# A change to a kernel

A Trainium2 kernel in raw Bass. Each change is traced through the code before it is run; then its result is given, and at the end why.

## The inputs

From the reference program:

~~~python
D_MODEL = 2048
BATCH = 1
SEQ = 256
DEPTH = 1
Q_BLOCK = 128
ROPE_THETA = 10000.0
NORM_EPS = 1e-6
MLA_HEADS = 8
MLA_NOPE_DIM = 128
MLA_ROPE_DIM = 64
MLA_V_DIM = 128
MLA_Q_LORA = 512
MLA_KV_LORA = 256
MLA_OUT = MLA_HEADS * MLA_V_DIM
DIFF_HEADS = 4
DIFF_HEAD_DIM = 128
DIFF_V_DIM = 2 * DIFF_HEAD_DIM
DIFF_W = DIFF_HEADS * 2 * DIFF_HEAD_DIM
DIFF_OUT = DIFF_HEADS * DIFF_V_DIM
MIX_WIDTH = MLA_OUT + DIFF_OUT
IN_SPLITS = (MLA_Q_LORA, MLA_KV_LORA, MLA_ROPE_DIM, DIFF_W, DIFF_W, DIFF_W)
IN_WIDTH = sum(IN_SPLITS)
MEM_TOKENS = 256
X_HEADS = 4
X_HEAD_DIM = 128
X_WIDTH = X_HEADS * X_HEAD_DIM
FFN_HIDDEN = int(math.ceil(8 * D_MODEL / 3 / 256) * 256)
PLE_DIM = 256
HEAD_DIM = 128
ATTN_HEADS = 8
RET_HEADS = 8
ATTN_WIDTH = ATTN_HEADS * HEAD_DIM
RET_WIDTH = RET_HEADS * HEAD_DIM
MIX_WIDTH_2 = ATTN_WIDTH + RET_WIDTH
IN_COLS = 3 * ATTN_WIDTH + 4 * RET_WIDTH
D_FF = -(-(8 * D_MODEL) // (3 * 256)) * 256
MOBA_BLOCK = 256
MOBA_TOPK = 3
MOBA_Q_CHUNK = 32
def setup_inputs(seed=0):
    out = dict(first_inputs(seed))
    for name, value in second_inputs(seed + 1).items():
        if name != "x":
            out[name + "_2"] = value
    return out
def setup_inputs(seed=0):
    import zlib
    import numpy as np
    out = dict(_drawn_inputs(seed))
    spreads = {}
    factors = {'g_q_lat': 8.0,
     'g_kv_lat': 8.0,
     'g_diff_sub': 3.783,
     'g_xattn': 8.0,
     'g_mem': 8.0,
     'g_ffn': 3.384,
     'q_norm_2': 8.0,
     'k_norm_2': 8.0,
     'g_ret_2': 2.997,
     'g_ple_2': 22.25,
     'b_ple_gate_2': 200.0}
    for name, (base, spread) in spreads.items():
        noise = np.random.default_rng([zlib.crc32(name.encode()), seed]).standard_normal(out[name].shape)
        drawn = base * np.exp(spread * noise) if base else spread * noise
        out[name] = __import__('jax').numpy.asarray(drawn.astype(out[name].dtype))
    for name, factor in factors.items():
        out[name] = (out[name] * factor).astype(out[name].dtype)
    return out
~~~

## The kernel

This version passes the check below. Parts that the changes do not touch are left out, as marked.

~~~python
from contextlib import ExitStack, contextmanager
import numpy as np
import concourse.bass as bass
from concourse import mybir
F32 = mybir.dt.float32
F32R = mybir.dt.float32r
I32 = mybir.dt.int32
ALU = mybir.AluOpType
ACT = mybir.ActivationFunctionType
AX = mybir.AxisListType
P = 128
T = 256
TT = T // P
D = 2048
KC = D // P
CB = 4
NB = CB * P
UK = 2
UE = UK * NB
RING = 4
# ... lines 21 to 27 left out
assert sum(GROUPS) * NB == HID and max(GROUPS) * CB <= KC
# ... lines 29 to 32 left out
BCOLS = CB * T
NBD = D // NB
# ... lines 35 to 40 left out
VN = sum(n for _, n in VECTORS)
# ... lines 42 to 54 left out
U_IN = (Q_LAT + 3 * 1024) // NB * (KC // UK) + U_KV
U_UQ = 3 * (Q_LAT // P // UK)
U_UKV = 4 * (KV_LAT // P // UK)
U_X = KC // UK
U_RES = D // NB * (KC // UK)
U_XO = D // NB * (CB // UK)
U_MLP = 2 * sum(GROUPS) * (KC // UK) + sum(D // NB * g * CB // UK for g in GROUPS)
# ... lines 62 to 69 stand in the diff
        self.fixed, self.per, self.turn = 0, 0, None
    def add(self, n=1):
        self.fixed += n
        return self.value()
    def value(self, back=0):
        if self.turn is None:
            return self.fixed - back
        return self.turn * self.per + (self.fixed - back)
# ... lines 78 to 81 left out
        for tally, per in counts.items():
            tally.turn, tally.per = turn, per
        yield turn
    for tally, per in counts.items():
# ... lines 86 to 105 left out
def nth(n, kinds):
    return sum(kind in kinds for kind, _ in JOBS[:n + 1])
# ... lines 108 to 112 left out
def two_blocks(nc: bass.Bass, stream, mem_in, mem_tok, x_in, x_tok, p_in, decay_in, vectors, rows_in,
               head_rows, consts, tables, positions, out):
    with ExitStack() as ctx:
        def sb(name, shape, dt=F32):
            return ctx.enter_context(nc.sbuf_tensor(name, shape, dt))
        def sem(name):
            return ctx.enter_context(nc.semaphore(name))
        raw = sb("raw", [P, RING, UE])
        w_hi = sb("w_hi", [P, RING, UE], F32R)
        w_lo = sb("w_lo", [P, RING, UE], F32R)
# ... lines 123 to 128 left out
        tmp_a = sb("tmp_a", [P, BCOLS])
        tmp_b = sb("tmp_b", [P, BCOLS])
# ... lines 131 to 146 left out
        acc = ctx.enter_context(nc.psum_tensor("acc", [P, 2, BCOLS], F32))
        pt = ctx.enter_context(nc.psum_tensor("pt", [P, 2, 2 * T], F32))
        po = ctx.enter_context(nc.psum_tensor("po", [P, 2, 2 * T], F32))
        raw_landed = [sem(f"raw_landed{i}") for i in range(RING)]
# ... lines 151 to 158 left out
        vec_landed = sem("vec_landed")
        con_landed = sem("con_landed")
        gains_landed = sem("gains_landed")
        tab_landed = sem("tab_landed")
        ones_ready = sem("ones_ready")
        out_stored = sem("out_stored")
        w_hi_ready = sem("w_hi_ready")
        first_half_ready = sem("first_half_ready")
        first_half_landed = sem("first_half_landed")
        raw_read = sem("raw_read")
        w_used = sem("w_used")
        block_taken = sem("block_taken")
        block_turned = sem("block_turned")
        hidden_turned = sem("hidden_turned")
        x_turned = sem("x_turned")
        rows_turned = sem("rows_turned")
        kept_turned = sem("kept_turned")
        final_ready = sem("final_ready")
        mean_ready = sem("mean_ready")
        rows_ready = sem("rows_ready")
        squares_ready = sem("squares_ready")
# ... lines 180 to 211 left out
        def x_of(b):
            return x[:, :].rearrange("p (t d) -> p t d", t=TT)[:, :, b * NB:(b + 1) * NB]
        def tile_of(t, i):
            return t[:, i * NB:(i + 1) * NB]
        def by_tile(ap):
            return ap.rearrange("p (t n) -> p t n", t=TT)
        def row_of(first, b):
            row = heads[:, first * T + b * NB:first * T + (b + 1) * NB]
            return row.rearrange("p (o n) -> p o n", o=1).broadcast_to([P, TT, NB])
# ... lines 221 to 231 left out
        def scores_of(n):
            kind, h = JOBS[n]
            at = 0 if kind == "diff" else n % 2 * 2 * T
            return acc[:, slot_of(n), at:at + (4 if kind in WIDE else 2) * T]
        def probs_of(n):
            kind, h = JOBS[n]
            if kind == "diff":
                return (tmp_b, tmp_d)[n % 2]
            if kind == "cross":
                return (tmp_a, tmp_b)[h // 2][:, h % 2 * 2 * T:(h % 2 + 1) * 2 * T]
# ... lines 242 to 257 left out
        NU = KC // UK
# ... lines 259 to 262 left out
        SINES = slice(2 * TT * N_FREQ, 4 * TT * N_FREQ)
        block = ctx.enter_context(nc.Block())
        @block.sync
        def _(sp):
# ... lines 267 to 275 left out
            sp.dma_start(raw[:, 0, 0:NB], first_unit[:, 0:NB]).then_inc(first_half_landed, 16)
            load_mem(1)
            sp.dma_start(raw[:, 0, NB:], first_unit[:, NB:]).then_inc(raw_landed[0], 16)
# ... lines 279 to 283 left out
            for r in range(RING, 2 * RING):
                sp.wait_ge(raw_read, r - RING + 1)
                load(r, r - RING)
                if r % 2:
                    load_mem(4 + (r - RING) // 2)
            with sp.Fori(1, UNITS // RING - 1) as i:
                for s in range(RING):
                    sp.wait_ge(raw_read, i * RING + (s + 1))
                    load(i * RING + (RING + s), s)
            for r in range(UNITS // RING * RING, UNITS):
                sp.wait_ge(raw_read, r - RING + 1)
                load(r, r % RING)
            for b in range(NBD - 1):
                sp.wait_ge(out_ready, b + 1)
                sp.dma_start(out.rearrange("p (t d) -> p t d", t=TT)[:, :, b * NB:(b + 1) * NB], x_of(b))\
                    .then_inc(out_stored, 16)
            for t in range(TT):
                sp.wait_ge(out_ready, NBD + t)
                sp.dma_start(out[:, (t + 1) * D - NB:(t + 1) * D], x[:, (t + 1) * D - NB:(t + 1) * D])\
                    .then_inc(out_stored, 16)
            sp.wait_ge(out_stored, 16 * (NBD - 1 + TT))
        @block.gpsimd
        def _(pool):
# ... lines 307 to 310 left out
            for b in range(NBD):
                pool.wait_ge(raw_read, 2 * (b + 1))
                pool.dma_start(block_of(heads, X_IN // CB + b), block_of(x_in, b)).then_inc(x_landed[b], 16)
            pool.wait_ge(raw_read, 2 * (NBD + 2))
            pool.dma_start(x[:, :], x_tok).then_inc(x_tok_landed, 16)
            pool.dma_start(gain_rows[:, :], head_rows.broadcast_to([P, 2 * P])).then_inc(gains_landed, 16)
            half = KC // 2 * T
            for part in range(2):
                pool.wait_ge(squares_ready, NBD + part * (2 + NBD // 2))
                pool.dma_start(x[:, half:], mem_tok[:, part * half:(part + 1) * half]).then_inc(mem_tok_landed, 16)
# ... lines 321 to 327 left out
            pool.wait_ge(head_split, MLA_H + X_H)
            load_row(G_ROW, ROWS.index("g_final"), final_landed)
            for half in range(2):
                pool.wait_ge(scores_done, N_MOBA + 4 * (half + 1))
                for i, first in enumerate((AQ, AK)):
                    pool.dma_start(chunks(heads, first + half * CB), block_of(decay_in, 2 * i + half))                        .then_inc(decay_landed[half], 16)
            pool.wait_ge(head_split, nth(len(JOBS), SPLIT))
            pool.dma_start(tab[:, 0:2 * T], p_in).then_inc(p_landed, 16)
            load_row(B_ROW, ROWS.index("b_ple_gate_2"), bias_landed)
        @block.tensor
        def _(pe):
            units, blocks, operands, evicts, rotated = (Tally() for _ in range(5))
            job = [0]
            norm, mix = (norm_hi, norm_lo), (mix_hi, mix_lo)
            def one_block(n_units, act, k0=0, token_major=False, need=None, mid=None, width=NB, per=UK,
                          part=None, back=0, halves=False):
                mids = mid or {}
                act_hi, act_lo = act
                part = part or range(n_units)
                if part[0] == 0:
                    blocks.add()
                    if blocks.fixed > 2:
                        pe.wait_ge(block_taken, blocks.value(2))
                    last_scored = [n for n in SCORED if SCORED[n] == blocks.fixed - 1]
                    if last_scored:
                        scores_read(last_scored[-1])
                slot = (blocks.fixed - 1 - back) % 2
                for ki in part:
                    units.add()
                    s = (units.fixed - 1) % RING
                    def passes(pairs, first, kks=range(min(per, KC - ki * per))):
                        for c in range(TT if token_major else CB):
                            for kk in kks:
                                k = k0 + ki * per + kk
                                clear = first and ki == 0 and kk == 0 and (token_major or c % 2 == 0)
                                for i, (w, a) in enumerate(pairs):
                                    if token_major:
                                        last = pe.matmul(acc[:, slot, c * NB:c * NB + width],
                                                         a[:, k * T + c * P:k * T + (c + 1) * P],
                                                         w[:, s, kk * width:(kk + 1) * width], start=clear and i == 0,
                                                         stop=ki == n_units - 1, skip_group_check=True)
                                    else:
                                        last = pe.matmul(acc[:, slot, c * T:(c + 1) * T],
                                                         w[:, s, kk * NB + c * P:kk * NB + (c + 1) * P],
                                                         a[:, k * T:(k + 1) * T], start=clear and i == 0,
                                                         stop=ki == n_units - 1, skip_group_check=True)
                        return last
                    if halves and ki == 0:
                        pe.wait_ge(first_half_ready, 1)
                        pe.wait_ge(operand_ready, 1)
                        passes(((w_hi, act_hi), (w_hi, act_lo)), True, (0,))
                    pe.wait_ge(w_hi_ready, units.value())
                    if need:
                        pe.wait_ge(*need(ki))
                    passes(((w_hi, act_hi), (w_hi, act_lo)), True, *([(1,)] if halves and ki == 0 else []))
                    pe.wait_ge(raw_read, units.value())
                    last = passes(((w_lo, act_hi),), False)
                    last.then_inc(w_used, 1)
                    if ki in mids:
                        mids[ki]()
            def last_units(act):
                act_hi, act_lo = act
                slot, first = (blocks.fixed - 1) % 2, units.fixed
                for t in range(TT):
                    for u in range(2):
                        s = (first + u) % RING
                        if t == 0:
                            units.add()
                            pe.wait_ge(w_hi_ready, units.value())
                            pe.wait_ge(raw_read, units.value())
                        for kk in range(UK):
                            k = (NU - 2 + u) * UK + kk
                            for w, a in ((w_hi, act_hi), (w_hi, act_lo), (w_lo, act_hi)):
                                last = pe.matmul(acc[:, slot, t * NB:(t + 1) * NB],
                                                 a[:, k * T + t * P:k * T + (t + 1) * P],
                                                 w[:, s, kk * NB:(kk + 1) * NB], start=False, stop=u == 1,
                                                 skip_group_check=True)
# ... lines 405 to 418 left out
            def turns_read():
                if operands.fixed:
                    pe.wait_ge(operand_ready, operands.value())
                if evicts.fixed:
                    pe.wait_ge(heads_ready, evicts.fixed)
            def turn(src, ready=None, n=CB, split=True, kept=False):
                pe.wait_ge(*(ready or (block_taken, blocks.value(1))))
# ... lines 426 to 432 left out
                operands.add(int(split))
                evicts.add(int(kept))
            def of_block(block):
                return lambda c, t: block[:, t * NB + c * P:t * NB + (c + 1) * P]
# ... lines 437 to 440 left out
            def turn_rotated():
                turn(of_block(tmp_a), (rope_ready, rotated.add()), split=False, kept=True)
            def turn_diff(half):
                def src(c, t):
                    at = (DQ + 4 * half + c // 2 * 2) * T + t * 2 * P + c % 2 * P
                    return heads[:, at:at + P]
                turn(src, (kept_scaled, half + 1))
            def operand_need(base):
                return lambda ki: (operand_ready, base + ki * UK // CB + 1)
            def residual(n_units, act, need=None, first=None, turned=turn_x, first_need=None):
                for b in range(NBD):
                    mid = {TURN_AT: turned(b - 1)} if 0 < b < NBD - 1 else first
                    one_block(n_units, act, token_major=True, need=need if b else first_need or need, mid=mid)
            def output(need, mids):
                early, late = range(NU // 2), range(NU // 2, NU)
                one_block(NU, mix, token_major=True, mid=mids, part=early)
                one_block(NU, mix, token_major=True, mid={ki - 4: mids[ki] for ki in mids if ki >= 4}, part=early)
                one_block(NU, mix, token_major=True, need=need, part=late, back=1)
                one_block(NU, mix, token_major=True, part=late)
                for b in range(2, NBD):
                    one_block(NU, mix, token_major=True)
                operands.add(3)
            def two_in_parts(n_units, act, cuts, need):
# ... lines 464 to 474 stand in the diff
                    base = operands.fixed
                    with turns(pe, n - 1, {units: 2 * NU, blocks: 2, operands: 1}):
                        one_block(NU, norm, token_major=True)
                        one_block(NU, norm, token_major=True)
                        operands.add()
                    down = operand_need(base)
                    nd = n * CB // UK
                    if n < CB:
                        two_in_parts(nd, mix, DOWN_CUTS, down)
                    for b in range(2 if n < CB else 0, NBD):
                        one_block(nd, mix, token_major=True, need=down)
                    operands.add()
                    if g == len(GROUPS) - 1:
                        operands.add(NBD - 1)
            def scores(n):
                kind, h = JOBS[n]
                dst = scores_of(n)
                if n in SCORED:
                    assert SCORED[n] == blocks.fixed
                    pe.wait_ge(block_taken, blocks.fixed - 1)
                    pe.wait_ge(heads_ready, evicts.fixed)
# ... lines 496 to 502 left out
                if kind == "ret":
                    for kk in range(TT):
                        last = pe.matmul(dst[:, kk * (T + P):(kk + 1) * T],
                                         heads[:, (RK + h) * T + kk * P:(RK + h) * T + (kk + 1) * P],
                                         heads[:, (RQ + h) * T + kk * P:(RQ + h + 1) * T],
                                         start=kk == 0, stop=True, skip_group_check=True)
                    last.then_inc(scores_done, 1)
                    return
                for comp in range(2 if kind == "diff" else 1):
                    parts = {"diff": [(heads, DQ + 2 * h + comp, DK + 2 * h + comp)],
                             "cross": [(heads, XQ + h, XK_T + h)], "moba": [(heads, AQ + h, AK + h)]}[kind]
                    for t in range(TT):
                        width = (t + 1) * P if kind == "moba" else T
                        for i, (src, q, k) in enumerate(parts):
                            at = (comp * TT + t) * T
                            last = pe.matmul(dst[:, at:at + width], src[:, q * T + t * P:q * T + (t + 1) * P],
                                             heads[:, k * T:k * T + width], start=t == 0 and i == 0,
                                             stop=i == len(parts) - 1, skip_group_check=True)
                last.then_inc(scores_done, 1)
            def latent_scores(n):
                assert SCORED[n] == SCORED[n + 1] == blocks.fixed
                pe.wait_ge(block_taken, blocks.fixed - 1)
                pe.wait_ge(heads_ready, evicts.fixed)
                if n:
                    scores_read(n - 1)
                for h in (n, n + 1):
                    for t in range(TT):
                        pe.matmul(scores_of(h)[:, t * T:(t + 1) * T],
                                  x[:, (QN + h) * T + t * P:(QN + h) * T + (t + 1) * P],
                                  heads[:, (KN + h) * T:(KN + h + 1) * T], start=t == 0, stop=False,
                                  skip_group_check=True)
                for t in range(TT):
                    for i, h in enumerate((n, n + 1)):
                        rows_ = slice(i * ROPE, (i + 1) * ROPE)
                        last = pe.matmul(scores_of(h)[:, t * T:(t + 1) * T],
                                         heads[rows_, (QR + h // 2) * T + t * P:(QR + h // 2) * T + (t + 1) * P],
                                         heads[rows_, KR * T:(KR + 1) * T], start=False, stop=True,
                                         skip_group_check=True)
                last.then_inc(scores_done, 2)
            def transposes(n):
# ... lines 543 to 550 left out
                for kk in range(TT):
                    for t in range(kk if kind == "moba" else 0, TT):
                        last = pe.transpose(pt[:, n % 2, kk * T + t * P:kk * T + (t + 1) * P],
                                            prob[:, t * T + kk * P:t * T + (kk + 1) * P], ident)
                last.then_inc(trans_done, 1)
                transposed[0] = n
            def values(n):
# ... lines 558 to 564 left out
                if kind == "diff":
                    pe.wait_ge(block_taken, blocks.fixed - 1)
                if kind in KEPT:
                    width, row, v0 = (2 * P, 8 * P, DV * T) if kind == "diff" else (P, 8 * P, RV * T)
                    for t in range(TT):
                        kks = range(TT if kind == "diff" else t + 1)
                        for kk in kks:
                            v = v0 + kk * row + h * width
                            last = pe.matmul(po[:, n % 2, t * width:(t + 1) * width],
                                             prob_t[:, kk * T + t * P:kk * T + (t + 1) * P], heads[:, v:v + width],
                                             start=t == 0 and kk == 0, stop=kk == kks[-1], skip_group_check=True)
                else:
                    first, row = {"mla": (MV, 8 * P), "cross": (XV, 4 * P), "moba": (AV, 8 * P)}[kind]
                    for kk in range(TT):
                        q0 = kk * P if kind == "moba" else 0
                        v = first * T + kk * row + h * P
                        last = pe.matmul(po[:, n % 2, q0:T], heads[:, v:v + P], prob_t[:, kk * T + q0:(kk + 1) * T],
                                         start=kk == 0, stop=kk == TT - 1, skip_group_check=True)
                last.then_inc(head_done, 1)
                job[0] = n + 1
            def cross(need, behind):
                blocks.add()
                assert blocks.fixed == B_XQ
                pe.wait_ge(block_taken, blocks.value(2))
                slot, first, n = (blocks.fixed - 1) % 2, units.fixed, N_CROSS
                def passes(ki, pairs, chunks_, clear):
                    for c in chunks_:
                        for kk in range(UK):
                            k = ki * UK + kk
                            for i, (w, a) in enumerate(pairs):
                                last = pe.matmul(acc[:, slot, c * T:(c + 1) * T],
                                                 w[:, (first + ki) % RING, kk * NB + c * P:kk * NB + (c + 1) * P],
                                                 a[:, k * T:(k + 1) * T],
                                                 start=clear and ki == 0 and kk == 0 and c % 2 == 0 and i == 0,
                                                 stop=ki == NU - 1, skip_group_check=True)
                    return last
                def unit(ki, chunks_=range(CB)):
                    pe.wait_ge(w_hi_ready, first + ki + 1)
                    pe.wait_ge(*need(ki))
                    passes(ki, ((w_hi, norm_hi), (w_hi, norm_lo)), chunks_, True)
                    pe.wait_ge(raw_read, first + ki + 1)
                    return passes(ki, ((w_lo, norm_hi),), chunks_, False)
                for ki in range(NU):
                    units.add()
                    if ki < NU - 3:
                        unit(ki).then_inc(w_used, 1)
# ... lines 611 to 615 left out
                unit(NU - 3, (2, 3)).then_inc(w_used, 1)
                pe.wait_ge(block_taken, blocks.fixed)
                scores(n)
                scores(n + 1)
                unit(NU - 2, (2, 3)).then_inc(w_used, 1)
                unit(NU - 1, (2, 3)).then_inc(w_used, 1)
# ... lines 622 to 636 left out
            for ki in range(NU):
                one_block(NU, mix, token_major=True, need=memory_need, part=range(ki, ki + 1), back=int(ki > 0),
                          halves=True)
                one_block(NU, mix, token_major=True, part=range(ki, ki + 1))
            one_block(NU, norm, token_major=True, need=operand_need(NBD + 2))
            operands.add(2 * NBD + 2)
            one_block(U_KV, norm, token_major=True, width=KV_W, per=KV_K,
                      mid={2: lambda: turn(of_block(tmp_a), (block_taken, 3))})
            lat = Q_LAT // P // UK
            one_block(lat, mix, need=lambda ki: (operand_ready, 2 * NBD + 3))
            one_block(lat, mix, mid={0: lambda: turn(of_block(tmp_b), (block_taken, 4), n=3, kept=True)})
            for i in range(4):
                one_block(1, mix, k0=CB, token_major=i >= 2, need=lambda ki: (operand_ready, 2 * NBD + 4))
            one_block(lat, mix, token_major=True)
            def whole(mid, act=norm):
# ... lines 652 to 657 left out
            whole({2: lambda: (scores(n), values(n - 2), values(n - 1)), 5: lambda: scores(n + 1)})
            whole({1: lambda: (scores(n + 2), transposes(n), transposes(n + 1)),
                   4: lambda: (scores(n + 3), values(n), values(n + 1))})
            pe.wait_ge(head_split, MLA_H)
            base = operands.fixed
            output(lambda ki: (operand_ready, base + ki * UK // CB - 1),
                   {0: lambda: (transposes(n + 2), transposes(n + 3)), 2: lambda: (values(n + 2), values(n + 3)),
                    3: lambda: turn_diff(0), 6: lambda: turn_diff(1)})
# ... lines 666 to 672 stand in the diff
            for b in range(4):
                whole({})
            whole({})
            n = N_MOBA
            whole({3: lambda: (scores(n), scores(n + 1)), 7: lambda: (transposes(n), transposes(n + 1))})
            for n in range(N_MOBA + 2, N_RET, 2):
                whole({3: lambda: (scores(n), scores(n + 1), values(n - 2), values(n - 1)),
                       7: lambda: (transposes(n), transposes(n + 1))})
            n = N_RET
            whole({2: lambda: (values(n - 2), values(n - 1))})
            for n in range(N_RET, len(JOBS), 4):
                whole({1: lambda: (scores(n), scores(n + 1)),
                       3: lambda: (values(n), values(n + 1), scores(n + 2), scores(n + 3)),
                       5: lambda: (values(n + 2), values(n + 3))})
            whole({})
            operands.add()
            pe.wait_ge(head_split, nth(len(JOBS), SPLIT))
# ... lines 690 to 696 stand in the diff
                one_block(1, mix, token_major=True, need=lambda ki: (operand_ready, base + NBD))
            for b in range(NBD):
                one_block(NU, norm, token_major=True, need=lambda ki: (operand_ready, base + NBD + (ki * UK >= 12)),
                          part=range(NU - 2) if b == NBD - 1 else None)
            last_units(norm)
            assert units.fixed == UNITS
        @block.scalar
        def _(act):
            raws, units, taken, rows, turned, hidden, squared_turns, finals, norms, kept_ = (Tally() for _ in range(10))
            job = [0]
            def take_raw():
                raws.add()
                at = raws.fixed - 1
                turn = at // RING + 1
                if raws.turn is not None:
                    turn = raws.turn * (raws.per // RING) + turn
                act.wait_ge(raw_landed[at % RING], turn * 16)
                return raw[:, at % RING, :]
            def split(n):
                for _ in range(n):
                    if units.turn is None and units.fixed == UNITS:
                        return
                    src = take_raw()
                    units.add()
                    if units.fixed > RING:
                        act.wait_ge(w_used, units.value(RING))
                    act.activation(w_hi[:, (units.fixed - 1) % RING, :], src, ACT.Copy).then_inc(w_hi_ready, 1)
            def during(n, at=None):
                for i in range(n):
                    split(1)
                    if at and i in at:
                        at[i]()
            def wait_taken(n=1):
                act.wait_ge(block_taken, taken.add(n))
# ... lines 731 to 751 left out
            def kept_hi(first, name, gains, src=None):
# ... lines 753 to 757 left out
                for c, g in enumerate(gains):
# ... lines 759 to 761 left out
            def block_squares(dst, junk, parts, width, scale=None):
                act.wait_ge(w_used, units.value(RING - 1))
                src = acc[:, taken.fixed % 2, :]
                taken.add()
                for t in range(TT):
                    for i in range(parts):
                        at = t * NB + i * width
# ... lines 769 to 775 left out
            def output(name, at):
                def squares(b):
                    wait_taken()
                    token_squares(x_of(b), 0, b, tmp_a)
                during(2 * NU, {**at, 11: lambda: squares(0), 15: lambda: squares(1)})
                for b in range(2, NBD):
                    during(NU, {0: lambda: x_hi_turned(0, name, tmp_d) if b == 2 else None,
                                5: lambda: x_hi_turned(b - 1, name)})
                    squares(b)
            def gate():
                act.wait_ge(w_used, units.value(RING - 1))
                src = acc[:, taken.fixed % 2, :]
                taken.add()
                for t in range(TT):
                    last = act.activation(tile_of(tmp_d, t), tile_of(src, t), ACT.Sigmoid, scale=r_col[:, t:t + 1])
                last.then_inc(func_ready, 1)
            def mlp(name, next_name, at, final=False, beside=None):
                def hidden_hi(i):
                    act.wait_ge(hidden_turned, hidden.add())
                    act.activation(block_of(mix_hi, i), tmp_c[:, :], ACT.Copy).then_inc(hi_ready, 1)
                def up():
                    split(1)
                    split(NU)
                    taken.add()
                for g, n in enumerate(GROUPS):
                    nd = n * CB // UK
                    if g == 0:
                        during(2 * NU - 3, at)
                        wait_rows()
                        gate()
                        split(3)
                        taken.add()
                    else:
                        split(NU - 1)
                        gate()
                        up()
                    with turns(act, n - 1, {units: 2 * NU, raws: 2 * NU, taken: 2, hidden: 1}) as i:
                        split(4)
                        hidden_hi(i)
                        split(NU - 5)
                        gate()
# ... lines 817 to 823 left out
                    for b in range(2 if n < CB else 0, NBD):
# ... lines 825 to 834 left out
                        if last:
                            wait_taken()
                            token_squares(x_of(b), 0, b, tmp_a)
# ... lines 838 to 914 left out
            act.activation(w_hi[:, 0, 0:NB], raw[:, 0, 0:NB], ACT.Copy).then_inc(first_half_ready, 1)
            mem_hi(1)
            act.activation(w_hi[:, 0, NB:], take_raw()[:, NB:], ACT.Copy).then_inc(w_hi_ready, 1)
            units.add()
            split(1)
            for i, n in enumerate((2, 2, 1)):
# ... lines 921 to 957 left out
            for half in range(2):
                rows_ = slice(half * P // 2, (half + 1) * P // 2)
# ... lines 960 to 972 left out
            during(NU, {0: lambda: mem_squares(0), 1: lambda: evicted(QR), 2: lambda: mem_squares(1),
                        3: lambda: exps_of(0), 7: lambda: copies_of(0)})
            during(NU, {2: lambda: mem_squares(2), 3: lambda: exps_of(2), 4: lambda: keep_of(0),
                        5: lambda: mem_squares(3), 7: lambda: copies_of(2)})
            during(NU, {2: lambda: column_root(r_mem), 3: lambda: exps_of(4),
                        4: lambda: keep_of(2), 7: lambda: copies_of(4)})
            during(NU, {3: lambda: exps_of(6), 4: lambda: keep_of(4),
                        7: lambda: copies_of(6)})
            n = MLA_H
            during(NU, {2: lambda: exps(n), 3: lambda: keep_of(n - 2),
                        5: lambda: exps(n + 1)})
            during(NU, {1: lambda: (copies_of(n), exps(n + 2)), 4: lambda: (exps(n + 3), keep_of(n)),
# ... lines 985 to 999 left out
            act.wait_ge(w_used, units.value(RING - 2))
            act.activation(chunks(heads, XQ + 2, 2), acc[:, taken.fixed % 2, 2 * T:], ACT.Copy)\
# ... lines 1002 to 1015 left out
            for b in range(NBD):
                split(CB // UK)
# ... lines 1018 to 1035 left out
            for b in range(3):
                n = N_MOBA + 2 * (b + 1)
                during(NU, {3: lambda: exps_of(n), 4: lambda: keep_of(n - 2),
                            7: lambda: copies_of(n)})
            n = N_RET
            during(NU, {2: lambda: keep_of(n - 2)})
            during(NU, {3: lambda: keep_of(n), 5: lambda: keep_of(n + 2), 7: lambda: column_root(r_head[:, 0, :])})
            taken.add(8)
            during(NU, {3: lambda: keep_of(n + 4), 5: lambda: keep_of(n + 6), 6: gate,
                        7: lambda: column_root(r_head[:, 1, :])})
            during(NU, {5: lambda: kept_hi(8, "g_ret_2", range(4), tmp_c), 6: gate})
# ... lines 1047 to 1050 left out
            mlp("g_ffn_2", "g_ple_2", {3: lambda: column_root(r_col), 4: lambda: x_hi_turned(3, "g_ffn_2")},
                beside=embedding_hi)
            for b in range(NBD):
                split(1)
                act.wait_ge(w_used, units.value(RING))
                act.activation(block_of(heads, PP // CB + b), acc[:, taken.fixed % 2, :], ACT.Copy)\
                    .then_inc(block_taken, 1)
                taken.add()
            column_root(r_col)
            for b in range(NBD - 1):
# ... lines 1061 to 1067 left out
                act.activation(tmp_b[:, :], tmp_a[:, :], ACT.Sigmoid).then_inc(func_ready, 1)
            split(NU)
            for t in range(TT):
                act.wait_ge(tile_taken, t + 1)
                act.activation(tile_of(tmp_b, t), tile_of(tmp_a, t), ACT.Sigmoid).then_inc(func_ready, 1)
            assert units.fixed == UNITS and raws.fixed == UNITS
        @block.vector
        def _(dve):
            raws, units, ends, taken, his, squared, sums, roots_n, funcs, rows, own, evicted, roped, moved = (
                Tally() for _ in range(14))
# ... lines 1078 to 1080 left out
            def next_raw():
                raws.add()
                return raw[:, (raws.fixed - 1) % RING, :]
            def split(n):
                for _ in range(n):
                    if units.turn is None and units.fixed == UNITS:
                        return
                    src = next_raw()
                    dve.wait_ge(w_hi_ready, units.add())
                    s = (units.fixed - 1) % RING
                    dve.tensor_tensor(w_lo[:, s, :], src, w_hi[:, s, :].bitcast(F32), ALU.subtract)\
                        .then_inc(raw_read, 1)
            def during(n, at=None):
                for i in range(n):
                    split(1)
                    if at and i in at:
                        at[i]()
            def block_end(n_units):
                dve.wait_ge(w_used, ends.add(n_units))
                taken.add()
                return acc[:, (taken.fixed - 1) % 2, :]
            def took(ins):
                ins.then_inc(block_taken, 1)
                dve.wait_ge(block_taken, taken.value())
            def take_scaled(n_units, dst, r):
                src = block_end(n_units)
# ... lines 1107 to 1109 left out
            def take_plain(n_units, dst):
                took(dve.tensor_copy(dst, block_end(n_units)))
            def take_token_major(n_units, first, width, b, r):
                src = block_end(n_units)
                for t in range(TT):
                    at = first * T + t * width + b * NB
                    last = dve.tensor_scalar(heads[:, at:at + NB], src[:, t * NB:(t + 1) * NB],
                                             r[:, t:t + 1], None, ALU.mult)
                took(last)
            def take_values(n_units, first, width, b):
                src = block_end(n_units)
                for t in range(TT):
                    at = first * T + t * width + b * NB
                    last = dve.tensor_copy(heads[:, at:at + NB], src[:, t * NB:(t + 1) * NB])
                took(last)
            def take_added(n_units, b):
                src = block_end(n_units)
                took(dve.tensor_tensor(x_of(b), x_of(b), by_tile(src), ALU.add))
            def take_times(n_units, dst, other):
                src = block_end(n_units)
                for t in range(TT):
                    last = dve.scalar_tensor_tensor(out=tile_of(dst, t), in0=tile_of(src, t), scalar=r_col[:, t:t + 1],
                                                    in1=tile_of(other, t), op0=ALU.mult, op1=ALU.mult)
                took(last)
# ... lines 1134 to 1139 left out
            def column_norm(name, n_units):
# ... lines 1141 to 1146 left out
                split(n_units - 6)
# ... lines 1148 to 1153 left out
            def head_mean(count, eps, kept, half, n=4 * TT):
                dve.wait_ge(kept_ready, kept)
                dve.tensor_scalar(r_head[:, half, 0:n], head_sq[:, half, 0:n], 1.0 / count, eps, ALU.mult, ALU.add)\
# ... lines 1157 to 1169 left out
            def rotated_from(src, cos, sin, d, took_by=None):
                by = dict(t=TT, d=d)
                half = d // 2
                src, prod, turned = (t.rearrange("p (t h d) -> p t h d", **by) for t in (src, tmp_a[:, :], tmp_b[:, :]))
                cos, sin = (t.rearrange("p (t o d) -> p t o d", o=1, **by).broadcast_to([P, TT, NB // d, d])
# ... lines 1175 to 1179 left out
                dve.tensor_tensor(turned[:, :, :, 0:half], src[:, :, :, half:d], sin[:, :, :, 0:half], ALU.mult)
                (took_by or link)(dve.tensor_tensor(turned[:, :, :, half:d], src[:, :, :, 0:half], sin[:, :, :, half:d],
                                                    ALU.mult))
                dve.tensor_tensor(tmp_a[:, :], tmp_a[:, :], tmp_b[:, :], ALU.add).then_inc(rope_ready, 1)
                roped.add()
            def rotate(n_units, cos, sin, d=P):
                rotated_from(block_end(n_units), cos, sin, d, took)
# ... lines 1187 to 1195 left out
            def turn_kept(quarter, half=0):
                if quarter == 0:
                    dve.wait_ge(kept_scaled, 2 + half + 1)
                rows_ = chunks(heads, RQ + half * CB).rearrange("p (c t n) -> p t c n", c=CB, t=TT)
# ... lines 1200 to 1202 left out
            def turn_rows(first, quarters):
                if quarters[0] == 0:
                    dve.wait_ge(rope_ready, roped.fixed)
                last = turn_quarters(chunks(heads, first), by_row(by_tile(tmp_a[:, :])), quarters)
# ... lines 1207 to 1213 left out
            def output(name, at):
                def take(b, n_units=NU):
                    take_added(n_units, b)
                    squared.add()
                during(2 * NU, {**at, 10: lambda: take(0, 12),
# ... lines 1219 to 1222 left out
                for b in range(2, NBD):
                    during(NU, {0: first_low if b == 2 else lambda: None,
# ... lines 1225 to 1227 left out
            def gate(dst=tmp_a, n_units=NU):
                dve.wait_ge(func_ready, funcs.add())
                take_times(n_units, dst, tmp_d)
# ... lines 1231 to 1236 left out
            def mlp(name, next_name, at, final=False, beside=None):
                def turn_hidden(quarters):
                    return turn_quarters(tmp_c[:, :], by_row(by_tile(tmp_b[:, :])), quarters)
                def hidden_low(i, src):
                    low(block_of(mix_lo, i), src, block_of(mix_hi, i))
                def up():
                    split(1)
                    split(NU - 1)
                    take_times(NU, tmp_b, tmp_a)
                    split(1)
                for g, n in enumerate(GROUPS):
                    nd = n * CB // UK
                    if g == 0:
                        during(2 * NU - 3, at)
                        gate(n_units=2 * NU - 2)
                        split(2)
                        take_times(2, tmp_b, tmp_a)
                        split(1)
                    else:
                        split(NU - 1)
                        gate()
                        up()
                    with turns(dve, n - 1, {units: 2 * NU, raws: 2 * NU, ends: 2 * NU, taken: 2, funcs: 1,
                                            his: 1}) as i:
                        split(1)
                        turn_hidden(range(2))
                        split(1)
# ... lines 1264 to 1267 left out
                        gate()
# ... lines 1269 to 1283 left out
                    for b in range(2 if n < CB else 0, NBD):
# ... lines 1285 to 1296 left out
                        elif b == 0 and n == CB:
# ... lines 1298 to 1374 left out
            def diff_scale(half):
                column_inverse(r_head[:, half, 0:4])
                link(dve.tensor_scalar(r_head[:, half, 0:4], r_head[:, half, 0:4], 1.0 - LAMBDA_INIT, None, ALU.mult))
                o = chunks(heads, DQ + 4 * half).rearrange("p (i d) -> p i d", d=2 * P)
                r = r_head[:, half, 0:4].rearrange("p (i o) -> p i o", o=1).broadcast_to([P, 4, 2 * P])
                dve.tensor_tensor(o, o, r, ALU.mult).then_inc(kept_scaled, 1)
            def ret_norm(half):
                by_row = chunks(heads, RQ + 4 * half).rearrange("p (i d) -> p i d", d=P)
                column_inverse(r_head[:, half, :])
                r = r_head[:, half, :].rearrange("p (i o) -> p i o", o=1).broadcast_to([P, 4 * TT, P])
                link(dve.tensor_tensor(by_row, by_row, r, ALU.mult))
            def ret_gate(half):
                by_head = chunks(heads, RQ + 4 * half).rearrange("p (h t d) -> p h t d", h=4, d=P)
                gate_ = chunks(heads, RG + 4 * half).rearrange("p (t h d) -> p h t d", h=4, d=P)
                dve.tensor_tensor(by_head, by_head, gate_, ALU.mult).then_inc(kept_scaled, 1)
            def kept_low(first, name, gains, rows_=both_pt):
                dve.wait_ge(hi_ready, his.add())
                for c, g in enumerate(gains):
# ... lines 1393 to 1409 left out
            for i, n in enumerate((0, 2, 2, 2)):
# ... lines 1411 to 1456 left out
            for t in range(TT):
                r = r_col[:, t:t + 1]
                wide, narrow = slice(t * N_FREQ, t * N_FREQ + P // 2), slice(t * N_FREQ + P // 2, (t + 1) * N_FREQ)
# ... lines 1460 to 1710 left out
            for b in range(NBD - 1):
# ... lines 1712 to 1718 left out
                dve.tensor_tensor(x_of(b), x_of(b), by_tile(tmp_b[:, :]), ALU.add).then_inc(out_ready, 1)
            b = NBD - 1
            split(NU)
            def last_biased(t):
                dve.wait_ge(tile_used, t + 1)
                biased(acc[:, taken.fixed % 2, :], b, t).then_inc(tile_taken, 1)
# ... lines 1725 to 1729 left out
            def last_added(t):
                dve.wait_ge(dve_done, own.value())
# ... lines 1732 to 1740 left out
def weight_units(w, columns=None):
# ... lines 1742 to 1754 left out
def output_units(w):
    units = weight_units(w).reshape(NBD, 2, -1, P, UE)
    early = units[:2].transpose(1, 0, 2, 3, 4)
    return np.concatenate([early.reshape(-1, P, UE), units[2:].reshape(-1, P, UE)])
def two_in_parts(first, second, cuts):
    return [w[at:end] for at, end in cuts for w in (first, second)]
# ... lines 1761 to 1779 left out
def stream_of(a):
# ... lines 1781 to 1790 left out
    rotated = len(w_uq) * 2 // 3
# ... lines 1792 to 1834 left out
    for name, value in arrays.items():
        arrays[name] = value = np.ascontiguousarray(value)
        aps.append(nc.dram_tensor(name, value.shape, mybir.dt.from_np(value.dtype), kind="ExternalInput").ap())
# ... lines 1838 to 1841 left out
~~~

## The check

Each version is built for the chip and then run in the instruction-level simulator with its race detector on. The run must end, and the outputs must be finite and agree with the reference within bounds. A version can fail by a data race, a semaphore race, a deadlock, NaN or inf, wrong values, a read of memory that it has not written, or a refusal by the build. The simulator fills memory that was never written with NaN and refuses most reads of bytes that still belong to an earlier tile.

## Change 1, to the kernel above

~~~diff
--- before.py
+++ after.py
@@ -62,8 +62,7 @@
 U_IN2 = 14 * (KC // UK)
 U_PLE = D // NB * (PLE // P // UK)
 UNITS = U_IN + U_UQ + U_UKV + 2 * U_X + U_RES + U_X + U_XO + U_MLP + U_IN2 + U_PLE + U_RES + U_MLP + U_RES
-FIRST_CUTS = ((0, 4), (4, 6), (6, 8))
-SECOND_CUTS = ((0, 6), (6, 8))
+FIRST_CUTS = SECOND_CUTS = tuple((i, i + 1) for i in range(8))
 DOWN_CUTS = ((0, 4), (4, 6))
 class Tally:
     def __init__(self):
@@ -464,11 +463,37 @@
                 for i, (at, end) in enumerate(cuts):
                     for back in (1, 0):
                         one_block(n_units, act, token_major=True, need=need, part=range(at, end), back=back * (i > 0))
-            def mlp(need, cuts):
+            def two_by_rows(n_units, act, need):
+                for _ in range(2):
+                    blocks.add()
+                    pe.wait_ge(block_taken, blocks.value(2))
+                slots = [(blocks.fixed - 2) % 2, (blocks.fixed - 1) % 2]
+                act_hi, act_lo = act
+                rows_of = (slice(0, P // 2), slice(P // 2, P))
+                for ki in range(n_units):
+                    units.add(2)
+                    pe.wait_ge(w_hi_ready, units.value())
+                    pe.wait_ge(*need(ki))
+                    pe.wait_ge(raw_read, units.value())
+                    ring = [(units.fixed - 2) % RING, (units.fixed - 1) % RING]
+                    for step in range(2 * TT):
+                        for kk in range(UK):
+                            k = ki * UK + kk
+                            for i, (w, a) in enumerate(((w_hi, act_hi), (w_hi, act_lo), (w_lo, act_hi))):
+                                for half in range(2):
+                                    block, t = divmod((step + 2 * half) % (2 * TT), TT)
+                                    r = rows_of[half]
+                                    last = pe.matmul(acc[:, slots[block], t * NB:(t + 1) * NB],
+                                                     a[r, k * T + t * P:k * T + (t + 1) * P],
+                                                     w[r, ring[block], kk * NB:(kk + 1) * NB],
+                                                     start=ki == 0 and step < TT and kk == 0 and i == 0,
+                                                     stop=ki == n_units - 1, skip_group_check=True)
+                    last.then_inc(w_used, 2)
+            def mlp(need, late):
                 for g, n in enumerate(GROUPS):
                     if g == 0:
-                        operands.add(len(cuts) - 1)
-                        two_in_parts(NU, norm, cuts, need)
+                        operands.add(late)
+                        two_by_rows(NU, norm, need)
                     else:
                         one_block(NU, norm, token_major=True)
                         one_block(NU, norm, token_major=True)
@@ -666,7 +691,7 @@
             cross(operand_need(base + 2), turn_x(NBD - 1))
             need = operand_need(operands.fixed)
             residual(CB // UK, mix, need=lambda ki: (head_split, MLA_H + UK * (ki + 1)))
-            mlp(need, FIRST_CUTS)
+            mlp(need, 2)
             need = operand_need(operands.fixed - (NBD - 1))
             assert blocks.fixed + 1 == B_AQ
             one_block(NU, norm, token_major=True, need=need, mid={2: turn_final(NBD - 1)})
@@ -690,7 +715,7 @@
             base = operands.fixed - 1
             operands.add()
             output(lambda ki: (operand_ready, base + ki * UK // CB - 1), {})
-            mlp(operand_need(base + 2), SECOND_CUTS)
+            mlp(operand_need(base + 2), 1)
             base = operands.fixed - (NBD - 1)
             operands.add()
             for b in range(NBD):
~~~

### Trace

1. Hunks in order.
- `FIRST_CUTS = SECOND_CUTS = tuple((i, i + 1) for i in range(8))` replaces ((0,4),(4,6),(6,8)) and ((0,6),(6,8)). It sets the order of the first gate and up units in the weight stream.
- New `two_by_rows` on the tensor queue: matmuls on partitions 0-63 and 64-127, all four banks of `acc`, `w_hi`/`w_lo` ring slots in pairs, `w_used` raised by 2.
- `mlp(need, late)` replaces `len(cuts) - 1`; group 0 calls `two_by_rows`.
- The two callers pass 2 and 1.
- The scalar and vector queues have no hunk.

2. Is the stream order what the new loop expects? Host `two_in_parts` returns `[w[at:end] for at, end in cuts for w in (first, second)]`. With unit-long cuts this is first[0], second[0], first[1], ..., second[7]. In the loop, `ring = [(units.fixed - 2) % RING, (units.fixed - 1) % RING]` and `ring[block]` picks block 0 from the earlier unit. The two match. The host lines that use the cut names are left out.

3. Operand counts: `len(FIRST_CUTS) - 1` was 2 and `len(SECOND_CUTS) - 1` was 1, so `late` keeps both tallies. `need(ki)` asks for chunk `ki*2//4`. Chunk 3 is first needed at ki=6, which is unit 13, as with both old orders. Chunk 2 is needed at unit 9, no earlier than before (9 and 5). No new early demand arises.

4. Banks: BCOLS = 1024 fp32 is 4 KiB, so each slot has two banks and each (slot, t) is one 2 KiB bank. Call them 0-3 by block*2+t. Step 0: half 0 writes bank 0, half 1 bank 2. Step 1: 1 and 3. Step 2: 2 and 0. Step 3: 3 and 1. Could two row tiles write one bank together, which the Trainium skill's PSUM page calls a collision? Bank 2 goes from half 1 (end of step 0) to half 0 (step 2), with six half-0 matmuls of step 1 between. The Trainium skill's TensorE page says matmuls start and end in program order. Step 2's half 0 follows step 1's half 0 on the same rows, which ends after step 0's half 1. That keeps the two apart. The wrap from step 3 to the next ki's step 0 has the same spacing.

5. Clearing: `start=ki == 0 and step < TT and kk == 0 and i == 0`. At ki=0, steps 0 and 1 clear banks 0, 2, 1, 3 once each, by the first writer. Steps 2 and 3 have start False and add the other half of the rows. Sums would be right once all eight ki are done.

6. Operand legality: K=64 starting at partition 0 or 64, output on 128 partitions, N=512. `latent_scores` has the same row offsets, though its element type is in lines left out. Both operands use the same `r`. Nothing printed refuses this.

7. Can pairs starve? Pair ki needs `w_hi_ready` and `raw_read` at base+2ki+2. The scalar queue's split of that unit waits for `w_used` base+2ki-2, which pair ki-2 already gave. The vector split follows `w_hi_ready`. So the ring of four holds two pairs. `w_used` rises 2, 4, ..., 16. The increment sits on the last matmul in program order, so it covers both halves.

8. Who takes the first block, and when? Vector group 0:
`during(2 * NU - 3, at)`
`gate(n_units=2 * NU - 2)`
`split(2)`
`take_times(2, tmp_b, tmp_a)`
With NU=8, `gate` goes through `block_end(14)`, i.e. `dve.wait_ge(w_used, ends.add(14))`: `w_used` at base+14. The second block is taken at base+16. In the old order the first block's units 6 and 7 were stream units 13 and 14, so its end was 14. In the new order its unit 7 is stream unit 15, and the pair that holds it raises `w_used` to base+16. At base+14 only ki=0..6 are done.

9. Does the scalar side wait longer? `gate` there has `act.wait_ge(w_used, units.value(RING - 1))` and then `Sigmoid` of `acc[:, taken.fixed % 2, :]`. In later groups `split(NU - 1)` precedes a gate whose block ends at 8, so 7 + lead - 3 = 8 gives a lead of 4. In group 0: 13 + 4 - 3 = 14. It also reads after ki=6. So both Sigmoid and the multiplication see k 0..13 of 16: 1792 of 2048 contraction rows.

10. Is this also an unordered access? Pair 7 waits `raw_read` at base+16. Before the gate the vector queue has split 13 units plus its lead. That lead's setup is in lines left out, but the counts bound it from below: `take_times(2)` after `split(2)` needs 15 + lead ≥ 16, and the gate needs 13 + lead ≥ 14, so the lead is at least 1. In `output`, `10: lambda: take(0, 12)` has 11 + lead ≥ 12, again tight at 1. With a lead of 1 or 2, `raw_read` stops at 14 or 15, so pair 7 cannot start until `split(2)`, which follows the vector gate, which follows `func_ready` from the scalar gate. Reads of banks 0 and 1 then lie wholly between pairs 6 and 7: ordered, but early. With a lead of 3 or more, pair 7 would run beside the reads and collide. The split placed just before `take_times(2)` fits either lead.

11. Does anything repair the sum later? Pair 7 adds the rest to banks 0 and 1 afterwards, but the next reader, `take_times(2)`, takes the second slot. The late part of the gate block is never read, and a later block clears the slot. The second block is complete at base+16, so only the gate values are short. No wait hangs: pair 7 gets its `raw_read`, and `w_used` reaches base+16. The same happens in the second layer's mlp, whose old cuts also ended the first block at 14.

12. NaN or never-written data: all four banks are cleared and written at ki=0, so the early read sees finite partial sums.

13. Weighing: stream, banks, flags and ring agree with each other, but both readers keep a block end of 14 where the block now ends at 16. One eighth of the contraction is missing from gate values for the first hidden block, in both its sigmoid and linear factor. That goes into x through the down projection, in both layers. The forecast is finite wrong values; a race on the same banks is the lesser possibility, if the vector lead is 3 or more.

Verdict before the run: it gives wrong values (chance of passing: 4 in 100).

### Result

The version failed with a data race.

~~~text
PsumBankConflict: PSUM bank conflict (core 0): PE WRITE(acc) and the earlier PE WRITE(acc) both use PSUM bank 2, partitions 0-31, and nothing orders them: the earlier instruction is PE instruction #2059 and engine PE is only synchronized with PE instructions through #2047. PSUM collision: two Tensor Engine matmuls from different row tiles (stationary operands at SBUF partitions 64 and 0, tiling mode 64x128) write the same PSUM bank quadrant (partitions 0-127 and 0-127) without ordering. The PE array runs different row tiles of one tiling mode concurrently; on trn2 this is NRT error 1004 (PSUM_COLLISION) at 4 or more fp32 columns per matmul and silently wrong sums at 1-2 columns.
Prior Instruction I-2743 :  PE Matmult out=[dt.float32@acc_set+1024:[[2048, 128], [1, 512]]] in=[dt.float32r@w_lo_set+263680:[[4096, 64], [1, 512]], dt.float32r@norm_hi_set+262400:[[4096, 64], [1, 128]]] start_tensor_calc=False stop_tensor_calc=False tile_size=(64, 128) tile_position=(64, 0) 
Current Instruction I-2756 :  PE Matmult out=[dt.float32@acc_set+1024:[[2048, 128], [1, 512]]] in=[dt.float32r@w_hi_set+1024:[[4096, 64], [1, 512]], dt.float32r@norm_hi_set:[[4096, 64], [1, 128]]] start_tensor_calc=False stop_tensor_calc=False tile_size=(64, 128) tile_position=(0, 0) 
~~~

## Trying a fix

The message sets two matmuls of `two_by_rows` against each other. Prior I-2743, PE #2059, is rows 64-127, kk 1, `w_lo`: the last of step 0, writing bank 2. Current I-2756 is rows 0-63, the first of step 2, on the same bank. The twelve matmuls of step 1 lie between, but PE is synchronized only through #2047, just before step 0. Step 4 took program order for separation; the rotation `(step + 2 * half) % (2 * TT)` needs a completed semaphore at each bank handover, including the wrap to the next ki. Waiting before every step leaves each pair of row tiles concurrent and no increment uncounted. Steps 8 to 11 name a second fault: both gate readers stop at 14 of 16 units. They must read after the last pair, in both layers.

~~~diff
--- before.py
+++ after.py
@@ -177,4 +177,5 @@
         rows_ready = sem("rows_ready")
         squares_ready = sem("squares_ready")
+        row_step_done = sem("row_step_done")
         sums_done = sem("sums_done")
         root_ready = sem("root_ready")
@@ -336,5 +337,5 @@
         @block.tensor
         def _(pe):
-            units, blocks, operands, evicts, rotated = (Tally() for _ in range(5))
+            units, blocks, operands, evicts, rotated, stepped = (Tally() for _ in range(6))
             job = [0]
             norm, mix = (norm_hi, norm_lo), (mix_hi, mix_lo)
@@ -478,4 +479,8 @@
                     ring = [(units.fixed - 2) % RING, (units.fixed - 1) % RING]
                     for step in range(2 * TT):
+                        if step:
+                            pe.wait_ge(row_step_done, stepped.value())
+                        elif ki:
+                            pe.wait_ge(w_used, units.value(2))
                         for kk in range(UK):
                             k = ki * UK + kk
@@ -489,4 +494,7 @@
                                                      start=ki == 0 and step < TT and kk == 0 and i == 0,
                                                      stop=ki == n_units - 1, skip_group_check=True)
+                        if step < 2 * TT - 1:
+                            last.then_inc(row_step_done, 1)
+                            stepped.add()
                     last.then_inc(w_used, 2)
             def mlp(need, late):
@@ -828,6 +836,7 @@
                         during(2 * NU - 3, at)
                         wait_rows()
+                        split(2)
                         gate()
-                        split(3)
+                        split(1)
                         taken.add()
                     else:
@@ -1274,7 +1283,7 @@
                     if g == 0:
                         during(2 * NU - 3, at)
-                        gate(n_units=2 * NU - 2)
                         split(2)
-                        take_times(2, tmp_b, tmp_a)
+                        gate(n_units=2 * NU)
+                        take_times(0, tmp_b, tmp_a)
                         split(1)
                     else:
~~~

Every change of row tile on a bank now follows a wait on the previous step's last matmul, through `row_step_done` or, at the wrap, `w_used`. The scalar gate waits for 13 + 2 + 4 - 3 = 16 and the vector gate for 16, while the vector splits that pair 7 needs come first; totals stay equal. The risks are the likely scalar lead of four, left-out callbacks that may not tolerate release by pairs, and rounding. A pass is more likely than not. Chance of passing: 73 in 100.

The patched version passed the check.

The pass confirms the race gone and bears out the moved gate reads only in company: no run tested those hunks alone, and none was on a chip. The patch cures the race, but with more order than needed. A bank changes row tile two steps later, yet each step waits for the one before, so the overlap between neighbouring steps is given up. The scalar lead of four is inferred from the gate of the later groups; the lines that set it are left out.

## Why change 1 failed

The deciding rule is in the message and the Trainium skill's PSUM page: software must synchronise different row tiles on one bank. Before the change `one_block` used all 128 rows, a single row tile.

Chip harm is unclear: overlap would give error 1004, but the TensorE page has matmuls start and end in program order, and six on the second writer's own rows stand between. The checker does not accept that.

The trace in hindsight. Step 4 went wrong. It found the right steps and the rule, then closed with "That keeps the two apart", taking program order and six intervening matmuls as an ordering. The loop of change 1 has no wait or increment inside `for step in range(2 * TT)`; with the rule, that was enough to find this race. The wrap was closed on the same ground. Step 13 then repeated that the banks agree, and ranked only a race of the readers, another pair.

Steps 8 to 11 describe a second fault, which holds on recount: the gate readers stop at 14 while the block is complete only at 16. The run stopped before it could show this. The patched version moves both reads to 16, but no run shows the failure that this mends.

To carry over. When matmuls are split into row tiles of one tiling mode that take turns on the same quadrants of a PSUM bank, look for a wait or an explicit drain between the last write of one row tile and the first of the other; queue order on the tensor engine does not satisfy this check.
